# A change to a kernel

A Trainium2 kernel in Tile for eight cores. Each change is traced through the code before it is run; then its result is given, and at the end why.

## The inputs

From the reference program:

~~~python
D_MODEL = 1024
BATCH = 1
SEQ = 128
DEPTH = 2
DEC_BATCH = 1
DEC_SEQ = 1024
PAST_LEN = 128
GRID_W = 64
N_HEADS = 8
N_KV_HEADS = 2
HEAD_DIM = 64
ATTN_WIDTH = N_HEADS * HEAD_DIM
KV_WIDTH = N_KV_HEADS * HEAD_DIM
CONV_WIDTH = D_MODEL // 4
CONV_GROUPS = 4
CONV_KSIZE = 31
HYENA_WIDTH = D_MODEL // 4
HYENA_ORDER = 2
HYENA_SHORT = 3
HYENA_POS_BANDS = 16
HYENA_POS_DIM = 1 + 2 * HYENA_POS_BANDS
HYENA_FILTER_HIDDEN = 64
HYENA_MIN_DECAY = math.log(1e-2) / 1.5
HYENA_MAX_DECAY = math.log(1e-2) / 0.3
MIX_WIDTH = ATTN_WIDTH + CONV_WIDTH + HYENA_WIDTH
IN_WIDTH = ATTN_WIDTH + 2 * KV_WIDTH + 2 * CONV_WIDTH + (HYENA_ORDER + 1) * HYENA_WIDTH
IN_SPLITS = (ATTN_WIDTH, ATTN_WIDTH + KV_WIDTH, ATTN_WIDTH + 2 * KV_WIDTH,
             ATTN_WIDTH + 2 * KV_WIDTH + 2 * CONV_WIDTH)
FFN_DIM = 2816
FFN_KSIZE = 3
ROPE_BASE = 10000.0
NORM_EPS = 1e-6
Q_BLOCK = 128
kernel_name = "hybrid_conv_gqa_hyena_prefix_dit_step"
~~~

The reference program's inputs, by name, type and shape, before any split over the cores:

~~~text
x_prompt: bfloat16 [1, 128, 1024]
x_sample: bfloat16 [1, 1024, 1024]
cache_k: bfloat16 [1, 2, 128, 2, 64]
cache_v: bfloat16 [1, 2, 128, 2, 64]
c: bfloat16 [1, 1024]
c_ctx: bfloat16 [1024]
norm1: bfloat16 [2, 1024]
norm2: bfloat16 [2, 1024]
w_mod: bfloat16 [2, 1024, 6144]
b_mod: bfloat16 [2, 6144]
w_in: bfloat16 [2, 1024, 2048]
q_norm: bfloat16 [2, 64]
k_norm: bfloat16 [2, 64]
conv_dw_w: bfloat16 [2, 31, 256]
conv_dw_b: bfloat16 [2, 256]
conv_gn_w: bfloat16 [2, 256]
conv_gn_b: bfloat16 [2, 256]
conv_pw_w: bfloat16 [2, 256, 256]
conv_pw_b: bfloat16 [2, 256]
hy_short_w: bfloat16 [2, 3, 768]
hy_short_b: bfloat16 [2, 768]
hy_f_w1: bfloat16 [2, 33, 64]
hy_f_b1: bfloat16 [2, 64]
hy_f_w2: bfloat16 [2, 64, 64]
hy_f_b2: bfloat16 [2, 64]
hy_f_w3: bfloat16 [2, 64, 1024]
hy_f_b3: bfloat16 [2, 1024]
hy_freq: bfloat16 [2, 64]
hy_bias: bfloat16 [2, 2, 256]
w_o: bfloat16 [2, 1024, 1024]
ffn_w_up: bfloat16 [2, 1024, 5632]
ffn_dw_w: bfloat16 [2, 3, 5632]
ffn_dw_b: bfloat16 [2, 5632]
ffn_w_down: bfloat16 [2, 2816, 1024]
final_norm: bfloat16 [1024]
~~~

## The kernel

This version passes the check below. Parts that the changes do not touch are left out, as marked.

~~~python
import math
import numpy as np
import ml_dtypes
from concourse import mybir
import concourse.bass as bass
from concourse.replica_groups import get_cc_xor_peer_info
from concourse.kernels.custom_comms.mesh import tile_mesh_alltoall_device, tile_mesh_allgather_device
AF = mybir.ActivationFunctionType
AL = mybir.AluOpType
AX = mybir.AxisListType
BF = mybir.dt.bfloat16
F32 = mybir.dt.float32
ALL = ("core_a", "core_b", "hbm")
GROUPS = [list(range(8))]
EPS = 1e-6
DBG = None
DBGSET = set()
def dbg(name, ap):
    if DBG is not None and name in DBGSET:
        DBG(name, ap)
def input_shard_spec():
    return {
        "x_prompt": (None, ALL, None),
        "x_sample": (None, ALL, None),
        "cache_k": (None, None, None, "core_a", None),
        "cache_v": (None, None, None, "core_a", None),
        "w_mod": (None, None, ALL),
        "b_mod": (None, ALL),
        "conv_dw_w": (None, None, ALL),
        "conv_dw_b": (None, ALL),
        "hy_bias": (None, None, ALL),
    }
def _constants():
# ... lines 34 to 79 left out
    for q in range(4):
        for h in range(2):
            j = 2 * q + h
            rows = slice(32 * q, 32 * q + 32)
            for k1 in range(1, 8):
                co, si = np.cos(2 * np.pi * j * k1 / 16), np.sin(2 * np.pi * j * k1 / 16)
# ... lines 86 to 92 left out
            for k1 in range(9):
                wgt = (1.0 if k1 in (0, 8) else 2.0) / 2048
                co, si = np.cos(2 * np.pi * j * k1 / 16) * wgt, -np.sin(2 * np.pi * j * k1 / 16) * wgt
                if k1 == 8:
                    w4[0:32, 4, h, cols] = co * I32
                else:
                    g, blk = (k1 - 1, 0) if 1 <= k1 <= 4 else ((k1 - 5, 2) if k1 >= 5 else (3, 2))
                    gr = slice(32 * g, 32 * g + 32)
                    w4[gr, blk, h, cols] = co * I32
                    if k1 != 0:
# ... lines 103 to 126 left out
def kernel(tc, ins, outs):
    nc = tc.nc
    V, A, P, T, SY = nc.vector, nc.scalar, nc.gpsimd, nc.tensor, nc.sync
    pid_sy = SY.partition_id()
    pid_p = P.partition_id()
    C = _constants()
    CD = {k: nc.inline_tensor(v, name="cst_" + k) for k, v in C.items()}
    def bc(ap, dim, n):
        shp = list(ap.shape)
        shp.insert(dim, n)
        return ap.unsqueeze(dim).to_broadcast(shp)
# ... lines 138 to 140 left out
    wp_ = es.enter_context(tc.sbuf_pool(name="wts", bufs=1))
    ap_ = es.enter_context(tc.sbuf_pool(name="act", bufs=1))
    pp = es.enter_context(tc.psum_pool(name="ps", bufs=2))
    def S2_tile():
        return pp.tile([128, 2, 512], F32, name="S", tag="S", bufs=2)
    def mm_tile():
        return pp.tile([128, 512], F32, name="mm", tag="mm", bufs=4)
    def mm_tile_bf():
        return pp.tile([128, 1024], BF, name="mmb", tag="mm", bufs=4)
    def cload(name, shape, dt, eng, src):
        t = cp.tile(shape, dt, name="c_" + name)
        eng.dma_start(out=t[:], in_=src)
        return t
    fpool = tc.sbuf_pool(name="startup", bufs=1)
    fp = fpool.__enter__()
    xs = fp.tile([128, 1024], BF, name="xs_in")
    xp = fp.tile([16, 1024], BF, name="xp_in")
    SY.dma_start(out=xs[:], in_=ins["x_sample"][0])
    SY.dma_start(out=xp[:], in_=ins["x_prompt"][0])
    stg = fp.tile([84, 128], BF, name="stg")
    A.dma_start(out=stg[0:8], in_=ins["c"][0].rearrange("(k p) -> k p", p=128))
    A.dma_start(out=stg[8:16], in_=ins["c_ctx"][:].rearrange("(k p) -> k p", p=128))
    c1 = cload("c1", [128, 384], BF, SY, CD["c1"][:, :])
    ident, ones, blk = c1[:, 0:128], c1[:, 128:256], c1[:, 256:384]
    def load_wmod(l):
        ws = []
        src = ins["w_mod"][l].rearrange("(k p) n -> p k n", p=128)
        for h in range(2):
            w = wp_.tile([128, 8, 2, 256], BF, name=f"wmod{l}", tag="up", bufs=4)
            wv = w[:].rearrange("p k a b -> p (k a b)")[:, 0 : 4 * 768].rearrange("p (k n) -> p k n", k=4)
            for j in range(2):
                SY.dma_start(out=wv[:, 2 * j : 2 * j + 2], in_=src[:, 4 * h + 2 * j : 4 * h + 2 * j + 2])
            ws.append(wv)
        return ws
    def load_win(l, gate=None, cgate=None):
        src = ins["w_in"][l].rearrange("(k p) n -> p k n", p=128)
        wq = wp_.tile([128, 8, 768], BF, name="wqkv")
        wc = wp_.tile([128, 8, 1280], BF, name="wch", tag="wch")
        def load(t, c, n, lo, k0=0):
            st = 4 if n == 256 else 2
            return [SY.dma_start(out=t[:, k : k + st, c : c + n], in_=src[:, k : k + st, lo : lo + n]) for k in range(k0, 8, st)]
        load(wq, 512, 256, 512)
        if gate is not None:
            V.tensor_copy(wq[0:1, 0, 0:1], gate)
        first = load(wq, 0, 512, 0)[0]
        if cgate is not None:
            V.tensor_copy(wc[0:1, 0, 512:513], cgate)
        with tc.issue_after(first.ins):
# ... lines 189 to 193 left out
    def load_wo(l, gate):
        w = ins["w_o"][l]
        t = wp_.tile([128, 8, 1280], BF, name="wo", tag="wch")[:].rearrange("p a b -> p (a b)")
# ... lines 197 to 206 left out
    def load_up(l, g):
        t = wp_.tile([128, 8, 2, 256], BF, name="up", tag="up", bufs=4)
        src = ins["ffn_w_up"][l].rearrange("(k p) n -> p k n", p=128)
        for a in range(2):
            for k in (0, 4):
                SY.dma_start(out=t[:, k : k + 4, a], in_=src[:, k : k + 4, 2816 * a + 256 * g : 2816 * a + 256 * (g + 1)])
        return t
    def load_dn(l, g):
        t = wp_.tile([128, 2, 1024], BF, name="dn", tag="dn", bufs=4)
        for f in range(2):
            SY.dma_start(out=t[:, f], in_=ins["ffn_w_down"][l][256 * g + 128 * f : 256 * g + 128 * f + 128])
        return t
    def prefetch(l):
        return {g: load_up(l, g) for g in range(4)}, {g: load_dn(l, g) for g in range(4)}
    wmod = {0: load_wmod(0)}
    ua, ub = [wp_.tile([128, 8, 2, 256], BF, name="sinbuf", tag="up", bufs=4)[:].rearrange("p k a b -> p (k a b)").bitcast(F32) for _ in range(2)]
# ... lines 223 to 225 left out
    A.dma_start(out=zt, in_=CD["z"][:, :])
    fw1_b = fp.tile([33, 2, 64], BF, name="fw1_b")
    P.dma_start(out=fw1_b[:], in_=ins["hy_f_w1"].rearrange("l z f -> z l f"))
    fw2_b = fp.tile([128, 64], BF, name="fw2_b")
    P.dma_start(out=fw2_b[:], in_=ins["hy_f_w2"].rearrange("l a b -> (l a) b"))
    hv_b = cp.tile([128, 3], BF, name="hv_b")
    for i, nm in enumerate(("hy_f_b1", "hy_f_b2", "hy_freq")):
        P.dma_start(out=hv_b[:, i : i + 1], in_=ins[nm].rearrange("l (f o) -> (l f) o", o=1))
# ... lines 234 to 242 left out
        A.dma_start(out=stg[r0 : r0 + n], in_=src)
    for hh in range(2):
        P.dma_start(out=stg[80:82, 64 * hh : 64 * hh + 64], in_=ins["q_norm"][:, :])
        P.dma_start(out=stg[82:84, 64 * hh : 64 * hh + 64], in_=ins["k_norm"][:, :])
    core = cp.tile([128, 800], F32, name="core")
    P.dma_start(out=core[:], in_=CD["core"][bass.ds(pid_p, 1)].rearrange("o p t -> (o p) t"))
    rot, cs, dec = core[:, 0:128], core[:, 128:416].rearrange("p (a t) -> p a t", a=2), core[:, 416:800]
    o_dwb, o_sw, o_sb, o_b3, o_hb = 62, 64, 82, 88, 96
    stv = cp.tile([100, 32], BF, name="stv")
    P.dma_start(out=stv[0:62], in_=ins["conv_dw_w"].rearrange("l k c -> (l k) c"))
    P.dma_start(out=stv[62:64], in_=ins["conv_dw_b"][:, :])
    P.dma_start(out=stv[64:82].rearrange("q (o c) -> q o c", o=1), in_=ins["hy_short_w"].rearrange("l k (a r c) -> (l k a) r c", a=3, r=8)[:, bass.ds(pid_p, 1), :])
    P.dma_start(out=stv[82:88].rearrange("q (o c) -> q o c", o=1), in_=ins["hy_short_b"].rearrange("l (a r c) -> (l a) r c", a=3, r=8)[:, bass.ds(pid_p, 1), :])
    P.dma_start(out=stv[88:96].rearrange("q (o c) -> q o c", o=1), in_=ins["hy_f_b3"].rearrange("l (a r c) -> (l a) r c", a=4, r=8)[:, bass.ds(pid_p, 1), :])
    P.dma_start(out=stv[96:100], in_=ins["hy_bias"].rearrange("l o c -> (l o) c"))
    fw3 = cp.tile([128, 4, 1, 32], BF, name="fw3")
    P.dma_start(out=fw3[:], in_=ins["hy_f_w3"].rearrange("l f (g r c) -> (l f) g r c", g=4, r=8)[:, :, bass.ds(pid_p, 1), :])
    epst = cp.tile([128, 1], F32, name="epst")
    V.memset(epst[:], EPS)
    identh = cp.tile([128, 128], BF, name="identh")
    P.tensor_scalar(out=identh[:], in0=ident, scalar1=0.5, scalar2=None, op0=AL.mult)
    onr = cp.tile([128, 128], BF, name="onr")
    P.memset(onr[:], 1.0)
    pt = mm_tile_bf()
    T.transpose(pt[:, 0:16], stg[0:16], ident[0:16, 0:16])
    scl = cp.tile([128, 8, 2], BF, name="scl")
    A.activation(scl[:].rearrange("p k c -> p c k"), pt[:, 0:16].rearrange("p (c k) -> p c k", c=2), AF.Silu)
    x = ap_.tile([128, 8, 144], F32, name="x")
    pt = mm_tile_bf()
    for k in range(8):
        T.transpose(pt[:, 128 * k : 128 * k + 128], xs[:, 128 * k : 128 * k + 128], ident)
    V.tensor_copy(x[:, :, 0:128], pt[:].rearrange("p (k t) -> p k t", k=8))
    pt = mm_tile_bf()
    for k in range(8):
        T.transpose(pt[:, 16 * k : 16 * k + 16], xp[:, 128 * k : 128 * k + 128], ident[0:16, 0:16])
    V.tensor_copy(x[:, :, 128:144], pt[:, 0:128].rearrange("p (k t) -> p k t", k=8))
    pt = mm_tile_bf()
    T.transpose(pt[:, 0:84], stg[:], ident[0:84, 0:84])
    vec = cp.tile([128, 68], F32, name="vec")
    V.tensor_copy(vec[:], pt[:, 16:84])
    nrm = vec[:, 0:40].rearrange("p (n k) -> p n k", k=8)
    bmod = vec[:, 40:52].rearrange("p (l i) -> p l i", l=2)
    gnv = vec[:, 52:64].rearrange("p (w l h) -> p w l h", w=3, l=2)
    gnh = cp.tile([128, 2, 2, 2], F32, name="gnh")
    V.tensor_scalar(out=gnh[:], in0=gnv[:, 0:2], scalar1=0.5, scalar2=None, op0=AL.mult)
    qkn = cp.tile([128, 2, 2], F32, name="qkn")
    V.tensor_scalar(out=qkn[:, 0], in0=vec[:, 64:66], scalar1=0.125, scalar2=None, op0=AL.mult)
    V.tensor_copy(qkn[:, 1], vec[:, 66:68])
    def modulation(l):
        ps = mm_tile()
        for i in range(6):
            for k in range(8):
                T.matmul(ps[:, 2 * i : 2 * i + 2], wmod[l][k // 4][:, k % 4, 128 * i : 128 * i + 128], scl[:, k, :], start=(k == 0), stop=(k == 7))
        mine = cp.tile([128, 6, 2], F32, name=f"modmine{l}")
        V.tensor_tensor(out=mine[:], in0=ps[:, 0:12].rearrange("p (i c) -> p i c", c=2), in1=bc(bmod[:, l], 2, 2), op=AL.add)
        allm = cp.tile([128, 8, 12], F32, name=f"modall{l}")
        tile_mesh_allgather_device(tc, allm[:], mine[:].rearrange("p i c -> p (i c)"), "R p f -> S p R f", replica_groups=GROUPS)
        return allm[:].rearrange("p r (i c) -> p (r i) c", c=2)
    def mod_scales(l, mv):
        A12 = cp.tile([128, 2, 8, 2], F32, name=f"A12_{l}")
        for j, kd in enumerate((1, 4)):
            V.scalar_tensor_tensor(
                out=A12[:, j], in0=mv[:, 8 * kd : 8 * kd + 8], scalar=1.0, in1=bc(nrm[:, 2 * j + l], 2, 2), op0=AL.add, op1=AL.mult
            )
        return A12
    junk = cp.tile([128, 4], F32, name="junk")
    def preload(func, after):
        with tc.issue_after(after.ins):
            A.activation(junk[:, 0:1], epst[:], func)
    nrm_last = [None]
    def keep_warm(n, rhs):
        ps = mm_tile()
        cols = 1
        for d in rhs.shape[1:]:
            cols *= d
        for _ in range(n):
            T.matmul(ps[:, 0:cols], ident, rhs, start=True, stop=True)
    def norm_stats(xt, warm=0):
        sq = ap_.tile([128, 8, 144], BF, name="sq", tag="sq")
        ps = mm_tile()
        for k0, k1 in ((0, 4), (4, 7), (7, 8)):
            A.activation(sq[:, k0:k1], xt[:, k0:k1], AF.Square)
            for k in range(k0, k1):
                T.matmul(ps[:, 0:144], ones, sq[:, k], start=(k == 0), stop=(k == 7))
        if warm:
            keep_warm(warm, sq[:, 5:8].rearrange("p k t -> p (k t)"))
        rs = ap_.tile([128, 144], F32, name="rs")
        A.activation(rs[:], ps[:, 0:144], AF.Sqrt, bias=epst[:])
        return rs
    def norm_rs(xt, Aa, Bb, outs_sp, edge=None, rs=None, warm=0):
        early = rs is not None
        rs = rs or norm_stats(xt, warm)
        xn = ap_.tile([128, 8, 144], F32, name="xn", tag="xn")
        if Bb is None:
            V.tensor_tensor(out=xn[:], in0=xt[:], in1=bc(Aa, 2, 144), op=AL.mult)
        else:
            for c, sl in ((0, slice(0, 128)), (1, slice(128, 144))):
                V.tensor_tensor(out=xn[:, :, sl], in0=xt[:, :, sl], in1=bc(Aa[:, :, c], 2, 128 if c == 0 else 16), op=AL.mult)
        if not early:
            V.reciprocal(rs[:], rs[:])
        if edge is not None:
            for c, sl in ((0, slice(0, 128, 127)), (1, slice(128, 144, 15))):
                V.tensor_tensor(out=edge[0][:, :, 2 * c : 2 * c + 2], in0=xn[:, :, sl], in1=bc(rs[:, sl], 1, 8), op=AL.mult)
            V.tensor_tensor(
                out=edge[1].rearrange("p k (c e) -> p k c e", c=2), in0=edge[0].rearrange("p k (c e) -> p k c e", c=2), in1=bc(Bb, 3, 2), op=AL.add
            )
        for h in range(2):
            ks = slice(4 * h, 4 * h + 4)
            if Bb is None:
                V.tensor_tensor(out=outs_sp[:, ks], in0=xn[:, ks], in1=bc(rs[:], 1, 4), op=AL.mult)
                continue
            V.tensor_tensor(out=xn[:, ks], in0=xn[:, ks], in1=bc(rs[:], 1, 4), op=AL.mult)
            for c, sl in ((0, slice(0, 128)), (1, slice(128, 144))):
                nrm_last[0] = V.tensor_tensor(
                    out=outs_sp[c][:, ks], in0=xn[:, ks, sl], in1=bc(Bb[:, ks, c], 2, 128 if c == 0 else 16), op=AL.add
                ).ins
        return xn
    mods = {0: modulation(0)}
    A12s = {}
    rs0 = norm_stats(x)
    V.reciprocal(rs0[:], rs0[:])
    hv = cp.tile([128, 4], F32, name="hv")
    V.tensor_scalar(out=hv[:, 0:1], in0=hv_b[:, 2:3], scalar1=1.0 / (2 * math.pi), scalar2=None, op0=AL.mult)
    for i in range(2):
        V.tensor_tensor(out=hv[:, 1 + i : 2 + i], in0=hv[:, 0:1], in1=hv_b[:, i : i + 1], op=AL.mult)
    V.tensor_copy(fw1, fw1_b[:].rearrange("z l f -> z (l f)"))
    V.memset(fw2, 0.0)
    for h in range(2):
        V.tensor_copy(fw2[64 * h : 64 * h + 64, 64 * h : 64 * h + 64], fw2_b[64 * h : 64 * h + 64])
    hid2 = cp.tile([128, 1152], BF, name="hid2")
    MAGIC = 12582912.0
    def sin_chunk(lhsT, rhs, bcol, o, w, ci):
        sl = slice(384 * ci, 384 * ci + 384)
        ps = mm_tile()
        T.matmul(ps[:, 0:384], lhsT, rhs[:, sl], start=True, stop=True)
        y, r = w[:, sl], rbuf[ci]
        A.activation(y, ps[:, 0:384], AF.Identity, scale=hv[:, 0:1], bias=hv[:, bcol : bcol + 1])
        V.tensor_scalar(out=r, in0=y, scalar1=MAGIC, scalar2=MAGIC, op0=AL.add, op1=AL.subtract)
        V.tensor_tensor(out=y, in0=y, in1=r, op=AL.subtract)
        A.activation(o[:, sl], y, AF.Sin, scale=6.283185)
    for ci in range(2):
        sin_chunk(fw1, zt, 1, hid1, hid1, ci)
    win, wing = load_win(0, mods[0][0:1, 0, 0:1])
    with tc.issue_after(wing):
        c2 = cload("c2", [128, 3776], BF, SY, CD["c2"][:, :])
        w1 = c2[:, 0:1472].rearrange("p (h n) -> p h n", h=2)
        mf = c2[:, 1472:3776].rearrange("p (k z b) -> p k z b", k=9, z=2)
        ckd = cp.tile([128, 2, 2, 64], BF, name="ckd")
        cvv = cp.tile([128, 2, 65], BF, name="cvv")
        P.memset(cvv[:, :, 64:65], 1.0)
        SY.dma_start(out=ckd[:, :, 0], in_=ins["cache_k"][0].rearrange("l t o d -> t l (o d)"))
        SY.dma_start(out=cvv[:, :, 0:64], in_=ins["cache_v"][0].rearrange("l t o d -> t l (o d)"))
        c3 = cload("c3", [128, 4768], BF, SY, CD["c3"][:, :])
        ei = c3[:, 0:3456].rearrange("p (k n) -> p k n", k=9)
        w4 = c3[:, 3456:4736].rearrange("p (b h m) -> p b h m", b=5, h=2)
        wpp = c3[:, 4736:4768]
        pww = cp.tile([128, 2, 2, 256], BF, name="pww")
        for l in range(2):
            SY.dma_start(out=pww[:, l], in_=ins["conv_pw_w"][l].rearrange("(h p) n -> p h n", p=128))
        wmod[1] = load_wmod(1)
    fpool.__exit__(None, None, None)
    v32 = cp.tile([128, 100], F32, name="v32")
    def make_v32(after):
        sb4 = ap_.tile([100, 4, 32], BF, name="sb4")
        with tc.issue_after(after):
            V.tensor_copy(sb4[:], bc(stv[:], 1, 4))
        pt = mm_tile_bf()
        T.transpose(pt[:, 0:100], sb4[:].rearrange("p a c -> p (a c)"), ident[0:100, 0:100])
        V.tensor_copy(v32[:], pt[:, 0:100])
    def dft_s1(u, po):
        pa = mm_tile()
        pb = mm_tile()
        for h in range(2):
            T.matmul(pa[:, 0:480], u[:, 128 * h : 128 * h + 128], w1[:, h, 0:480], start=(h == 0), stop=(h == 1))
        for h in range(2):
            T.matmul(pb[:, 0:256], u[:, 128 * h : 128 * h + 128], w1[:, h, 480:736], start=(h == 0), stop=(h == 1))
        T.matmul(pb[:, 256:288], u[0:32, po : po + 128], ident[0:32, 0:32], start=True, stop=True)
        a = ap_.tile([128, 768], BF, name="dftA", tag="dftA", bufs=2)
        A.copy(a[:, 0:480], pa[:, 0:480])
        V.tensor_copy(a[:, 480:768], pb[:, 0:288])
        return a
    def pair(a, s):
        return a[:, 672 + 32 * s : 768].rearrange("p (x c) -> p x c", c=32)[:, :: (2 - s), :]
    KA, KB = {}, {}
    for o in range(2):
        KA[o] = cp.tile([128, 2, 7, 2, 32], BF, name=f"KA{o}")
        KB[o] = cp.tile([128, 2, 2, 2, 64], BF, name=f"KB{o}")
    def ffront(l, o):
        fl = []
        for d in range(2):
            ps = mm_tile()
            g = 2 * o + d
            lw = fw3[64 * l : 64 * l + 64, g, 0, :]
            for q in range(4):
                T.matmul(ps[32 * q : 32 * q + 32, 0:256], lw, hid2[64 * l : 64 * l + 64, 256 * q : 256 * q + 256], start=True, stop=True)
                T.matmul(ps[32 * q : 32 * q + 32, 256:384], lw, hid2[64 * l : 64 * l + 64, 1024:1152], start=True, stop=True)
            f = ap_.tile([128, 384], F32, name=f"filt{d}", tag=f"filt{d}")
# ... lines 440 to 445 left out
        fe = ap_.tile([128, 384], BF, name="fe", tag=f"fe{o}")
        fo = ap_.tile([128, 384], BF, name="fo", tag=f"fo{o}")
        V.tensor_tensor(out=fe[:], in0=fl[0][:], in1=fl[1][:], op=AL.add)
        V.tensor_tensor(out=fo[:], in0=fl[0][:], in1=fl[1][:], op=AL.subtract)
        return fe, fo
    def fdft(f):
        fe, fo = f
        ae = dft_s1(fe, 256)
        ao = dft_s1(fo, 256)
        return ae, ao
# ... lines 456 to 469 left out
        ka, kb = KA[o], KB[o]
# ... lines 471 to 475 left out
        V.tensor_scalar(out=ka[:, 1, :, 1], in0=ka[:, 1, :, 0], scalar1=-1.0, scalar2=None, op0=AL.mult)
# ... lines 477 to 479 left out
        V.tensor_scalar(out=kb[:, 1, :, 1], in0=kb[:, 1, :, 0], scalar1=-1.0, scalar2=None, op0=AL.mult)
    def fback(o, f):
        fspec(o, fdft(f))
    upk = ap_.tile([128, 286 + 62], BF, name="upk")
    hpk = ap_.tile([128, 3, 390], BF, name="hpk")
    halo = ap_.tile([128, 10, 8, 4], BF, name="halo")
# ... lines 486 to 488 left out
    ones_col = cp.tile([128, 8, 1], BF, name="ones_col")
    P.memset(ones_col[:], 1.0)
    for l in range(2):
# ... lines 492 to 495 left out
        hbuf = mx.tile([128, 4608], BF, name="hbuf", tag="PT", bufs=2)
        hT = hbuf[:, 0:1152].rearrange("p (k t) -> p k t", k=8)
        hL = hbuf[:, 1152:2304].rearrange("p (k t) -> p k t", k=8)
        xn = norm_rs(x, A12[:, 0], mv[:, 0:8], (hT[:, :, 0:128], hT[:, :, 128:144]), rs=rs0 if l == 0 else None, warm=9)
        for h in range(2):
            ks = slice(4 * h, 4 * h + 4)
            for c, sl in ((0, slice(0, 128)), (1, slice(128, 144))):
                P.tensor_tensor(out=xn[:, ks, sl], in0=xn[:, ks, sl], in1=bc(mv[:, ks, c], 2, 128 if c == 0 else 16), op=AL.add)
            hlo = P.tensor_tensor(out=hL[:, ks], in0=xn[:, ks], in1=hT[:, ks], op=AL.subtract)
        if l == 0:
            with tc.issue_after(nrm_last[0]):
# ... lines 507 to 521 left out
        for b in range(2):
            for hx in range(2):
                for m in (2 * b, 2 * b + 1):
                    for k in range(8):
                        T.matmul(
                            qs[:, b, 144 * (m % 2) : 144 * (m % 2) + 144],
                            wq[:, k, 128 * m : 128 * m + 128],
                            (hL if hx else hT)[:, k],
                            start=(hx == 0 and m % 2 == 0 and k == 0),
                            stop=(hx == 1 and m % 2 == 1 and k == 7),
                        )
        sendA = mx.tile([128, 8, 354], BF, name="sendA", tag="sendA")
        sendVp = mx.tile([16, 8, 64], BF, name="sendVp")
        kvp = mx.tile([16, 256], BF, name="kvp")
        P.memset(sendA[:, :, 352:354], 1.0)
        V.tensor_copy(
            sendA[:, :, 288:352].rearrange("p (h s) d -> p h s d", h=2), bc(vp[:, 0:128].rearrange("p (h d) -> p h d", h=2), 2, 4)
        )
        A.copy(kvp[:, 128:256], vp[0:16, 128:256])
        P.tensor_copy(sendVp[:].rearrange("p (h s) d -> p h s d", h=2), bc(kvp[:, 128:256].rearrange("p (h d) -> p h d", h=2), 2, 4))
        f5 = mx.tile([128, 4608], BF, name="f5", tag="PT", bufs=2)
        f5v = lambda i: f5[:, 1440 * i : 1440 * i + 1440].bitcast(F32).rearrange("p (a t) -> p a t", a=5)
# ... lines 544 to 554 left out
        rqf = rq[:].rearrange("p a t -> p (a t)")
        A.activation(rqf[:, 576:720], msk[:, 0:144], AF.Ln, bias=epst[:])
        A.activation(rqf[:, 0:576].rearrange("p (a b) -> p a b", a=2), ms[:, :, 0:288], AF.Ln, bias=epst[:])
        rqi = A.activation(rqf, rqf, AF.Exp, scale=-0.5)
        qn = f5v(1)
        qnf = qn[:].rearrange("p a t -> p (a t)")
        V.tensor_scalar(out=qnf[:, 576:720], in0=kp[:, 0:144], scalar1=qkn[:, 1, l : l + 1], scalar2=None, op0=AL.mult)
# ... lines 562 to 569 left out
        sendH = mx.tile([96, 8, 144], BF, name="sendH")
# ... lines 571 to 581 left out
        recvH = mx.tile([96, 8, 144], BF, name="recvH")
# ... lines 583 to 591 left out
        qb = f5v(2)
        V.tensor_tensor(out=qa[:], in0=qn[:], in1=bc(cs[:, 0], 1, 5), op=AL.mult)
        V.tensor_tensor(out=qb[:, 4], in0=rpk[:, 0:144], in1=cs[:, 1], op=AL.mult)
        V.tensor_tensor(
            out=qb[:, 0:4].rearrange("p (a b) t -> p a b t", a=2),
            in0=rp[:, :, 0:288].rearrange("p a (b t) -> p a b t", b=2),
            in1=bc(bc(cs[:, 1], 1, 2), 1, 2),
            op=AL.mult,
        )
        V.tensor_tensor(out=qa[:], in0=qa[:], in1=qb[:], op=AL.add)
        V.tensor_tensor(out=qa[:], in0=qa[:], in1=rq[:], op=AL.mult)
        kr = mx.tile([128, 144], BF, name="kr")
# ... lines 604 to 608 left out
        for hh in range(2):
            for d in range(2):
                (V if d else P).tensor_copy(sendA[64 * d : 64 * d + 64, 4 * hh : 4 * hh + 4, 144:288], bc(kr[64 * hh : 64 * hh + 64], 1, 4))
        pk = mm_tile_bf()
        T.transpose(pk[0:16, 0:128], kr[:, 128:144], ident)
        V.tensor_copy(kvp[:, 0:128], pk[0:16, 0:128])
        recvA = mx.tile([128, 8, 354], BF, name="recvA")
        recvVp = mx.tile([128, 64], BF, name="recvVp")
        kvg = ap_.tile([128, 256], BF, name="kvg")
        sg = mx.tile([128, 288], F32, name="sg", tag="gnr")
        with tc.issue_after(rqi.ins):
            A.activation(sg[:], gp[:, 0:288], AF.Tanh, scale=0.5)
        sendU = mx.tile([32, 8, 144], BF, name="sendU", tag="su")[:].rearrange("p a b -> p (a b)")[:, 0:1024].rearrange("p (a b) -> p a b", a=8)
        sendUp = mx.tile([32, 8, 16], BF, name="sendUp")
        capv = cap[:, 0:288].rearrange("p (h t) -> p h t", h=2)
        sgv = sg[:].rearrange("p (h t) -> p h t", h=2)
        recvU = mx.tile([32, 8, 144], BF, name="recvU", tag="ru")[:].rearrange("p a b -> p (a b)")[:, 0:1024]
        recvUp = mx.tile([32, 128], BF, name="recvUp")
        tile_mesh_alltoall_device(tc, recvH[:], sendH[:], replica_groups=GROUPS)
        tile_mesh_alltoall_device(tc, recvA[:], sendA[:], replica_groups=GROUPS)
        dg = mx.tile([128, 31, 128], BF, name="diag")
        with tc.issue_after(hlo.ins):
            P.tensor_tensor(out=dg[:], in0=bc(identh[:], 1, 31), in1=bc(v32[:, 31 * l : 31 * l + 31], 2, 128), op=AL.mult)
        if l == 0:
            with tc.issue_after(hlo.ins):
                P.tensor_copy(ckd[:, :, 1], ckd[:, :, 0])
            ckT = cp.tile([128, 2, 128], BF, name="ckT")
# ... lines 636 to 639 left out
        sendM = mx.tile([96, 8, 144], BF, name="sendM")
        hs = mx.tile([128, 3, 388], BF, name="hs")
        ht = mx.tile([128, 388], BF, name="ht", tag="hyu2")
        ht1 = mx.tile([128, 388], BF, name="ht1")
        hy = {"u": hs[:, 0]}
        def hcopy(a):
            cpy = V.tensor_copy if a == 0 else A.copy
            rows = slice(32 * a, 32 * a + 32)
            for q in range(4):
                pr = slice(32 * q, 32 * q + 32)
                cpy(hpk[pr, a, 1:257].rearrange("p (r t) -> p r t", r=2), recvH[rows, 2 * q : 2 * q + 2, 0:128])
            cpy(hpk[0:32, a, 259:387].rearrange("p (r t) -> p r t", r=8), recvH[rows, :, 128:144])
        def hhalo(a0, a1, eng):
            for q in range(1, 4):
                p0, p1 = slice(32 * q - 32, 32 * q), slice(32 * q, 32 * q + 32)
                eng.tensor_copy(hpk[p1, a0:a1, 0:1], hpk[p0, a0:a1, 256:257])
                eng.tensor_copy(hpk[p0, a0:a1, 257:258], hpk[p1, a0:a1, 1:2])
        def hshort(a):
            wcol = lambda k: v32[:, o_sw + 9 * l + 3 * k + a : o_sw + 9 * l + 3 * k + a + 1]
            bcol = v32[:, o_sb + 3 * l + a : o_sb + 3 * l + a + 1]
            tv = ht if a == 0 else ht1
            V.tensor_scalar(out=hs[:, a], in0=hpk[:, a, 0:388], scalar1=wcol(0), scalar2=bcol, op0=AL.mult, op1=AL.add)
            for k in (1, 2):
                V.tensor_scalar(out=tv[:], in0=hpk[:, a, k : k + 388], scalar1=wcol(k), scalar2=None, op0=AL.mult)
                V.tensor_tensor(out=hs[:, a], in0=hs[:, a], in1=tv[:], op=AL.add)
        def h_s1(o):
            hy["a"] = dft_s1(hy["u"], 258)
        def h_s2(o):
            a = hy["a"]
            x1 = mm_tile()
            for k1 in range(1, 8):
                b = (k1 - 1) * 96
                oc = (k1 - 1) * 64
                T.matmul(x1[:, oc : oc + 64], mf[:, k1, 0], a[:, b + 32 : b + 96], start=True, stop=False)
                T.matmul(x1[:, oc : oc + 64], mf[:, k1, 1], a[:, b : b + 64], start=False, stop=True)
            x2 = mm_tile()
            for s, k1 in ((0, 0), (1, 8)):
                for z in range(2):
                    T.matmul(x2[:, 128 * s + 64 * z : 128 * s + 64 * z + 64], mf[:, k1, z], pair(a, s), start=True, stop=True)
            p1 = mx.tile([128, 2, 448], BF, name="hyp1")
            p2 = mx.tile([128, 2, 256], BF, name="hyp2")
            V.tensor_tensor(out=p1[:], in0=bc(x1[:, 0:448], 1, 2), in1=KA[o][:].rearrange("p z k y c -> p z (k y c)"), op=AL.mult)
            V.tensor_tensor(out=p2[:], in0=bc(x2[:, 0:256], 1, 2), in1=KB[o][:].rearrange("p z s y c -> p z (s y c)"), op=AL.mult)
            hy["p"] = p1, p2
        def h_s3(o):
            p1, p2 = hy["p"]
            def terms(k1, prompt=False):
                if 1 <= k1 <= 7:
                    b = (k1 - 1) * 64
                    return [p1[:, 0, b : b + 32], p1[:, 1, b + 32 : b + 64], p1[:, 0, b + 32 : b + 64], p1[:, 1, b : b + 32]]
                b = (0 if k1 == 0 else 128) + (32 if prompt else 0)
                return [p2[:, 0, b : b + 32], p2[:, 1, b + 64 : b + 96], p2[:, 0, b + 64 : b + 96], p2[:, 1, b : b + 32]]
            b1 = mm_tile()
            b2 = mm_tile()
            for half, ks in ((0, (1, 2, 3, 4)), (1, (5, 6, 7, 0))):
                for ti in range(4):
                    for g, k1 in enumerate(ks):
                        rhs = ei[:, k1, 128:384] if ti < 2 else ei[:, k1, 0:256]
                        T.matmul(b1[32 * g : 32 * g + 32, 256 * half : 256 * half + 256], terms(k1)[ti], rhs, start=(ti == 0), stop=(ti == 3))
            for ti in range(4):
                for g, (k1, pm) in enumerate(((8, False), (0, True), (8, True))):
                    rhs = ei[:, k1, 128:256] if ti < 2 else ei[:, k1, 0:128]
                    T.matmul(b2[32 * g : 32 * g + 32, 0:128], terms(k1, pm)[ti], rhs, start=(ti == 0), stop=(ti == 3))
            bs1 = mx.tile([128, 512], BF, name="hyb1")
            bs2 = mx.tile([96, 128], BF, name="hyb2")
# ... lines 705 to 707 left out
        def h_s4(o):
# ... lines 709 to 717 left out
            yt = mx.tile([128, 388], F32, name="hyy")
            V.scalar_tensor_tensor(out=yt[:, 0:256], in0=u[:, 0:256], scalar=hbc, in1=yp[:, 0:256], op0=AL.mult, op1=AL.add)
            V.scalar_tensor_tensor(out=yt[0:32, 258:386], in0=u[0:32, 258:386], scalar=hbc[0:32], in1=yp[0:32, 258:386], op0=AL.mult, op1=AL.add)
            if o == 0:
                u2 = mx.tile([128, 388], BF, name="hyu2", tag="hyu2")
# ... lines 723 to 726 left out
        def h_s4a():
            h_s4(1)
        def h_s4b():
            yt = hy["y"]
            for q in range(4):
                pr = slice(32 * q, 32 * q + 32)
                P.tensor_tensor(
                    out=sendM[64:96, 2 * q : 2 * q + 2, 0:128],
                    in0=yt[pr, 0:256].rearrange("p (r t) -> p r t", r=2),
                    in1=hs[pr, 2, 0:256].rearrange("p (r t) -> p r t", r=2),
                    op=AL.mult,
                )
            P.tensor_tensor(
                out=sendM[64:96, :, 128:144],
                in0=yt[0:32, 258:386].rearrange("p (r t) -> p r t", r=8),
                in1=hs[0:32, 2, 258:386].rearrange("p (r t) -> p r t", r=8),
                op=AL.mult,
            )
        cv_ = {}
        def c_copy():
            for q in range(4):
                lo, hi = max(0, 256 * q - 15), min(1024, 256 * q + 271)
                A.copy(upk[32 * q : 32 * q + 32, lo - (256 * q - 15) : hi - (256 * q - 15)], recvU[:, lo:hi])
                lo, hi = max(0, 32 * q - 15), min(128, 32 * q + 47)
                V.tensor_copy(upk[32 * q : 32 * q + 32, 286 + lo - (32 * q - 15) : 286 + hi - (32 * q - 15)], recvUp[:, lo:hi])
        def c_mm(i0, i1):
            if i0 == 0:
                cv_["ps"] = mm_tile()
            for i in range(i0, i1):
                cps = cv_["ps"][:, 0:288].rearrange("p (r t) -> p r t", r=2)
                T.matmul(cps[:, :, 0:128], dg[:, i, :], upk[:, i : i + 256].rearrange("p (r t) -> p r t", r=2), start=(i == 0), stop=False)
                T.matmul(cps[:, :, 128:144], dg[:, i, :], upk[:, 286 + i : 318 + i].rearrange("p (r t) -> p r t", r=2), start=False, stop=(i == 30))
        def c_send():
            cps = cv_["ps"]
            sendV2 = mx.tile([32, 8, 144], BF, name="sendV2", tag="su")
            for q in range(4):
                pr = slice(32 * q, 32 * q + 32)
                A.activation(
                    sendV2[:, 2 * q : 2 * q + 2, :],
                    cps[pr, 0:288].rearrange("p (r t) -> p r t", r=2),
                    AF.Identity,
                    bias=v32[pr, o_dwb + l : o_dwb + l + 1],
                )
            cv_["r"] = mx.tile([32, 8, 144], BF, name="recvV2", tag="ru")
            tile_mesh_alltoall_device(tc, cv_["r"][:], sendV2[:], replica_groups=GROUPS)
        nmx = mx.tile([128, 2, 8], F32, name="nmx")
        dmx = ap_.tile([128, 8, 144], BF, name="sq", tag="sq")
        def kt(i):
            return recvA[:, i, 144:272] if i < 8 else ckT[:, l]
        def vt(i):
            return recvA[:, i, 288:353] if i < 8 else cvv[:, l]
        def p_cache(h):
            sc = mm_tile()
            for t in range(4):
                T.matmul(sc[:, 128 * t : 128 * t + 128], recvA[:, 4 * h + t, 0:128], ckT[:, l], start=True, stop=True)
            V.tensor_reduce(out=nmx[:, 1, 4 * h : 4 * h + 4], in_=sc[:].rearrange("p (t s) -> p t s", t=4), axis=AX.X, op=AL.max, negate=True)
        def p_max(t):
            sc = S2_tile()
            T.matmul(sc[:, 0, :], recvA[:, t, 0:128], recvA[:, 0:4, 144:272], start=True, stop=True)
            T.matmul(sc[:, 1, :], recvA[:, t, 0:128], recvA[:, 4:8, 144:272], start=True, stop=True)
            V.tensor_reduce(out=nmx[:, 0, t : t + 1], in_=sc[:].rearrange("p a b -> p (a b)"), axis=AX.X, op=AL.max, negate=True)
        def p_diag(h):
            nmb = mx.tile([128, 4], F32, name="nmb", bufs=2)
            V.tensor_tensor(out=nmb[:], in0=nmx[:, 0, 4 * h : 4 * h + 4], in1=nmx[:, 1, 4 * h : 4 * h + 4], op=AL.min)
            for t in range(4):
                V.tensor_scalar(out=dmx[:, 4 * h + t, 0:128], in0=ident, scalar1=nmb[:, t : t + 1], scalar2=None, op0=AL.mult)
        at = {}
        steps = [(h, i) for h in range(2) for i in range(9)]
        def sp(j):
            st = S2_tile()
            pair_ = steps[2 * j : 2 * j + 2]
            for b, (h, i) in enumerate(pair_):
                if i == 0:
                    at["p", h] = mx.tile([128, 4608], BF, name="PT", tag="PT", bufs=2)[:].rearrange("p (i q) -> p i q", i=9)
                T.matmul(st[:, b], kt(i), recvA[:, 4 * h : 4 * h + 4, 0:128], start=True, stop=False)
                T.matmul(st[:, b], onr[:], dmx[:, 4 * h : 4 * h + 4, 0:128], start=False, stop=True)
            (h0, i0), (h1, i1) = pair_
            if h0 == h1:
                A.activation(at["p", h0][:, i0 : i0 + 2], st[:], AF.Exp)
            else:
                A.activation(at["p", h0][:, i0], st[:, 0], AF.Exp)
                A.activation(at["p", h1][:, i1], st[:, 1], AF.Exp)
        def pv(j):
            for h, i in steps[2 * j : 2 * j + 2]:
                a_pv(h, i)
        def a_pv(h, i):
            if i == 0:
                at["o", h] = mm_tile()
            for t in range(4):
                T.matmul(
                    at["o", h][:, 65 * t : 65 * t + 65], at["p", h][:, i, 128 * t : 128 * t + 128], vt(i), start=(i == 0 and t == 0), stop=(i == 8 and t == 3)
                )
        def a_out(h):
            pov = at["o", h][:, 0:260].rearrange("p (t d) -> p t d", t=4)
            rr = mx.tile([128, 4], F32, name="rr", bufs=2)
            V.reciprocal(rr[:], pov[:, :, 64])
            ot = mx.tile([128, 4, 64], BF, name="ot", bufs=2)
            V.tensor_tensor(out=ot[:], in0=pov[:, :, 0:64], in1=bc(rr[:], 2, 64), op=AL.mult)
            at["t", h] = ot
        def a_send(h):
            ot = at["t", h]
            oT = mm_tile_bf()
            for t in range(4):
                T.transpose(oT[0:64, 128 * t : 128 * t + 128], ot[:, t], ident)
            return A.copy(sendM[0:64, 4 * h : 4 * h + 4, 0:128], oT[0:64, 0:512].rearrange("p (r t) -> p r t", r=4))
        def q_max():
            qpc = mx.tile([128, 128], BF, name="qpc")
            P.tensor_copy(qpc[:].rearrange("p (r t) -> p r t", r=8), recvA[:, :, 128:144])
            sc = mm_tile()
            T.matmul(sc[:, 0:128], qpc[:], recvA[:, :, 272:288], start=True, stop=True)
            nb = mx.tile([128, 1], F32, name="nb")
            V.tensor_reduce(out=nb[:], in_=sc[:, 0:128], axis=AX.X, op=AL.max, negate=True)
            at["prob"] = mx.tile([128, 128], BF, name="prob")
            at["ss"] = mx.tile([128, 1], F32, name="ss")
            A.activation(at["prob"][:], sc[:, 0:128], AF.Exp, bias=nb[:], accum_out=at["ss"][:])
        def q_tr():
            pta = mm_tile_bf()
            T.transpose(pta[:, 0:128], at["prob"][:], ident)
            at["pT"] = mx.tile([128, 128], BF, name="probT")
            V.tensor_copy(at["pT"][:], pta[:, 0:128])
        def q_pv():
            po = mm_tile()
            T.matmul(po[:, 0:64], at["pT"][:], recvVp[:], start=True, stop=True)
            rr = mx.tile([128, 1], F32, name="rrp")
            V.reciprocal(rr[:], at["ss"][:])
            at["otp"] = mx.tile([128, 64], BF, name="otp")
            V.tensor_scalar(out=at["otp"][:], in0=po[:, 0:64], scalar1=rr[:], scalar2=None, op0=AL.mult)
        def q_send():
            oT = mm_tile_bf()
            T.transpose(oT[0:64, 0:128], at["otp"][:], ident)
            A.copy(sendM[0:64, :, 128:144], oT[0:64, 0:128].rearrange("p (r t) -> p r t", r=8))
        gn = {}
        def g_mean():
            cv = mx.tile([128, 2, 144], BF, name="cv", tag="cv")
            for s in range(4):
                V.tensor_copy(cv[32 * s : 32 * s + 32], cv_["r"][:, s::4, :])
            gn["cv"] = cv
        def g_mean2():
            cvf = gn["cv"][:].rearrange("p h t -> p (h t)")
            mu = mm_tile()
            T.matmul(mu[:, 0:288], blk, cvf, start=True, stop=True)
            gn["d"] = mx.tile([128, 288], F32, name="gnd")
            V.tensor_tensor(out=gn["d"][:], in0=cvf, in1=mu[:, 0:288], op=AL.subtract)
            gn["q"] = mx.tile([128, 288], BF, name="gnq")
            V.tensor_tensor(out=gn["q"][:], in0=gn["d"][:], in1=gn["d"][:], op=AL.mult)
        def g_var():
            va = mm_tile()
            T.matmul(va[:, 0:288], blk, gn["q"][:], start=True, stop=True)
            dd = gn["d"]
            w = ap_.tile([128, 8, 144], F32, name="xn", tag="xn")[:].rearrange("p k t -> p (k t)")
            v, y, t = w[:, 0:288], w[:, 288:576], w[:, 576:864]
            I32 = mybir.dt.int32
            V.tensor_scalar(out=v, in0=va[:, 0:288], scalar1=EPS, scalar2=None, op0=AL.add)
            yield
            V.tensor_scalar(out=t.bitcast(I32), in0=v.bitcast(I32), scalar1=1, scalar2=None, op0=AL.logical_shift_right)
            yield
            V.tensor_scalar(out=y.bitcast(I32), in0=t.bitcast(I32), scalar1=-1.0, scalar2=1597463007.0, op0=AL.mult, op1=AL.add)
            V.tensor_scalar(out=v, in0=v, scalar1=-0.5, scalar2=None, op0=AL.mult)
            yield
            for _ in range(2):
                V.tensor_tensor(out=t, in0=y, in1=y, op=AL.mult)
                yield
                V.tensor_tensor(out=t, in0=t, in1=v, op=AL.mult)
                yield
                V.scalar_tensor_tensor(out=y, in0=t, scalar=1.5, in1=y, op0=AL.add, op1=AL.mult)
                yield
            V.tensor_tensor(out=dd[:], in0=dd[:], in1=y, op=AL.mult)
            yield
            for h in range(2):
                V.tensor_scalar(
                    out=dd[:, 144 * h : 144 * h + 144],
                    in0=dd[:, 144 * h : 144 * h + 144],
                    scalar1=gnh[:, 0, l, h : h + 1],
                    scalar2=gnh[:, 1, l, h : h + 1],
                    op0=AL.mult,
                    op1=AL.add,
                )
            while True:
                yield
        def g_act():
            dd = gn["d"]
            gn["r"] = mx.tile([128, 288], F32, name="gnr", tag="gnr")
            A.activation(gn["r"][:], dd[:], AF.Tanh)
        def g_act2():
            dd, gr = gn["d"], gn["r"]
            gn["u"] = mx.tile([128, 2, 144], BF, name="cu")
            V.scalar_tensor_tensor(out=gn["u"][:].rearrange("p h t -> p (h t)"), in0=gr[:], scalar=1.0, in1=dd[:], op0=AL.add, op1=AL.mult)
        def g_pw():
            pwp = mm_tile()
            for m in range(2):
                for h in range(2):
                    T.matmul(pwp[:, 144 * m : 144 * m + 144], pww[:, l, h, 128 * m : 128 * m + 128], gn["u"][:, h], start=(h == 0), stop=(h == 1))
            gn["o"] = mx.tile([128, 2, 144], BF, name="cvo", tag="cv")
            for m in range(2):
                V.tensor_scalar(out=gn["o"][:, m], in0=pwp[:, 144 * m : 144 * m + 144], scalar1=gnv[:, 2, l, m : m + 1], scalar2=None, op0=AL.add)
        with tc.manual_schedule(engines={mybir.EngineType.PE, mybir.EngineType.Activation, mybir.EngineType.DVE, mybir.EngineType.Pool}):
            keep_warm(9, c1[:, 0:384])
            for s in range(4):
                pr = slice(32 * s, 32 * s + 32)
                V.scalar_tensor_tensor(out=sendU[:, s::4, :], in0=sgv[pr, :, 0:128], scalar=1.0, in1=capv[pr, :, 0:128], op0=AL.add, op1=AL.mult)
                V.scalar_tensor_tensor(out=sendUp[:, s::4, :], in0=sgv[pr, :, 128:144], scalar=1.0, in1=capv[pr, :, 128:144], op0=AL.add, op1=AL.mult)
            hcopy(0)
            hhalo(0, 1, V)
            hshort(0)
            if l == 1:
                h_s1(0)
            tile_mesh_alltoall_device(tc, recvU.rearrange("p (r t) -> p r t", r=8), sendU, replica_groups=GROUPS)
            tile_mesh_alltoall_device(tc, recvUp[:].rearrange("p (r t) -> p r t", r=8), sendUp[:], replica_groups=GROUPS)
            tile_mesh_alltoall_device(tc, recvVp[:], sendVp[:], "R t S d -> S (R t) d", replica_groups=GROUPS)
            tile_mesh_allgather_device(tc, kvg[:], kvp[:], "R t d -> S (R t) d", replica_groups=GROUPS)
            p_cache(0)
            if l == 0:
                p_max(0)
                fback(0, ff0[0])
                h_s1(0)
            h_s2(0)
            if l == 1:
                p_max(0)
            hcopy(1)
            hcopy(2)
            hhalo(1, 3, V)
            p_max(1)
            h_s3(0)
            c_copy()
            hshort(1)
            p_max(2)
            wo, wog = load_wo(l, kvg[0:1, 0:1])
            if l == 0:
                with tc.issue_after(wog):
                    pre = prefetch(0)
            ups, dns = pre
            h_s4(0)
            c_mm(0, 12)
            p_max(3)
            p_diag(0)
            if l == 0:
                fback(1, ff0[1])
                with tc.issue_after(wog):
                    stf = []
                    for ll in range(2):
                        st = ap_.tile([44, 4, 128], BF, name="stf", tag=f"filt{ll}")
                        SY.dma_start(out=st[:, 0:3], in_=ins["ffn_dw_w"][ll].rearrange("k (f p) -> f k p", p=128))
                        SY.dma_start(out=st[:, 3], in_=ins["ffn_dw_b"][ll].rearrange("(f p) -> f p", p=128))
                        stf.append(st)
            h_s1(1)
            q_max()
            p_cache(1)
            c_mm(12, 20)
            sp(0)
            q_tr()
            p_max(4)
            h_s2(1)
            c_mm(20, 31)
            c_send()
            q_pv()
            p_max(5)
            sp(1)
            pv(0)
            q_send()
            p_max(6)
            h_s3(1)
            if l == 0:
                mods[1] = modulation(1)
            sp(2)
            g_mean()
            g_mean2()
            pv(1)
            p_max(7)
            h_s4a()
            p_diag(1)
            sp(3)
            pv(2)
            sp(4)
            gv = g_var()
            for _ in range(5):
                next(gv)
            hshort(2)
            h_s4b()
            pv(3)
            sp(5)
            for _ in range(5):
                next(gv)
            pv(4)
            a_out(0)
            for _ in range(4):
                next(gv)
            sp(6)
            pv(5)
            sp(7)
            pv(6)
            sp(8)
            a_send(0)
            pv(7)
            g_act()
            pv(8)
            a_out(1)
            g_act2()
            last_act = a_send(1)
            g_pw()
            keep_warm(5, c1[:, 0:384])
        cvo = gn["o"]
        if l == 0:
            fwv = cp.tile([128, 2, 4, 44], F32, name="fwv")
            pt = mm_tile_bf()
            for ll in range(2):
                for k in range(4):
                    T.transpose(pt[:, 176 * ll + 44 * k : 176 * ll + 44 * k + 44], stf[ll][:, k], ident[0:44, 0:44])
            V.tensor_copy(fwv[:].rearrange("p l k f -> p (l k f)"), pt[:, 0:352])
        recvM = mx.tile([128, 8, 354], BF, name="recvM", tag="sendA")[0:96].rearrange("p a b -> p (a b)")[:, 0:1152].rearrange("p (a b) -> p a b", a=8)
        tile_mesh_alltoall_device(tc, recvM, sendM[:], replica_groups=GROUPS)
        woah, woc = wo
        def bigps(N):
            a, b = S2_tile(), mm_tile()
            return lambda m: a[:, m // 3, N * (m % 3) : N * (m % 3) + N] if m < 6 else b[:, N * (m - 6) : N * (m - 6) + N]
        mo = bigps(144)
        for m in range(8):
            for h in range(2):
                T.matmul(mo(m), woc[:, h, 128 * m : 128 * m + 128], cvo[:, h], start=(h == 0), stop=False)
            for r in range(8):
                T.matmul(mo(m), woah[:, r, 128 * m : 128 * m + 128], recvM[:, r], start=False, stop=(r == 7))
        def residual(ps, N, p0, gkind):
            tp = ap_.tile([128, 8, 16], F32, name="resp")
            for m in range(8):
                A.activation(tp[:, m], ps(m)[:, p0 : p0 + 16], AF.Copy, scale=mv[:, 8 * gkind + m, 1:2])
            for m in range(8):
                if m == 4:
                    V.tensor_tensor(out=x[:, :, 128:144], in0=x[:, :, 128:144], in1=tp[:], op=AL.add)
                V.scalar_tensor_tensor(
                    out=x[:, m, 0:128], in0=ps(m)[:, 0:128], scalar=mv[:, 8 * gkind + m, 0:1], in1=x[:, m, 0:128], op0=AL.mult, op1=AL.add
                )
        residual(mo, 144, 128, 2)
        if l == 0:
            dbg("x1", x[:])
        mixc.__exit__(None, None, None)
        ffc = tc.sbuf_pool(name=f"ffn{l}", bufs=1, reuse_waits="tile")
        fx = ffc.__enter__()
        preload(AF.Sqrt, last_act)
        h2 = fx.tile([128, 8, 148], BF, name="h2")
        edge = fx.tile([128, 8, 4], BF, name="edge")
        edgef = fx.tile([128, 8, 4], F32, name="edgef")
        norm_rs(x, A12[:, 1], mv[:, 24:32], (h2[:, :, 1:129], h2[:, :, 131:147]), (edgef[:], edge[:]), warm=12)
        hmid = halo[:, 1:9].rearrange("p r k e -> p r (k e)")
        tile_mesh_allgather_device(tc, hmid, edge[:].rearrange("p k e -> p (k e)"), "R p f -> S p R f", replica_groups=GROUPS)
        V.tensor_copy(h2[:, :, 0:131:130], halo[:, bass.ds(pid_v, 1)].rearrange("p o k e -> p (o k) e")[:, :, 1:4:2])
        V.tensor_copy(h2[:, :, 129:148:18], halo[:, bass.ds(pid_v + 2, 1)].rearrange("p o k e -> p (o k) e")[:, :, 0:3:2])
        if l == 0:
            dbg("h2", h2[:])
        for g in range(4, 11):
            ups[g] = load_up(l, g)
        for g in range(4, 11):
            dns[g] = load_dn(l, g)
        SY.dma_start(out=outs[2][0, l].rearrange("t h d -> t (h d)"), in_=kvg[:, 0:128])
        SY.dma_start(out=outs[3][0, l].rearrange("t h d -> t (h d)"), in_=kvg[:, 128:256])
        if l == 0:
            with tc.issue_after(wog):
                win, _ = load_win(1, cgate=h2[0:1, 0, 0:1])
            pre = prefetch(1)
        act = fx.tile([128, 22, 146], BF, name="actv")
        for g in range(11):
            if l == 0 and 2 <= g < 8:
                with tc.issue_after(gate_pe), tc.issue_after(gate_v):
                    o, stage = divmod(g - 2, 3)
                    if stage == 0:
                        fst = ffront(1, o)
                    elif stage == 1:
                        fst = fdft(fst)
                    else:
                        fspec(o, fst)
            up = ups[g]
# ... lines 1096 to 1100 left out
            u8 = fx.tile([128, 4, 148], BF, name="u8", bufs=3)
            A.copy(u8[:].rearrange("p (a b) t -> p a (b t)", a=2), ps[:, :, 0:296])
            t0 = fx.tile([128, 4, 146], BF, name="t0", bufs=3)
            t1 = fx.tile([128, 4, 146], BF, name="t1", bufs=3)
            t2 = fx.tile([128, 4, 146], BF, name="t2", bufs=3)
# ... lines 1106 to 1117 left out
        for f in range(22):
            for m in range(8):
                T.matmul(
                    dp(m), dns[f // 2][:, f % 2, 128 * m : 128 * m + 128], act[:, f], start=(f == 0 and m % 3 == 0), stop=(f == 21 and m in (2, 5, 7))
                )
        preload(AF.Sqrt, last_act)
# ... lines 1124 to 1129 left out
    yb = fx.tile([128, 8, 144], BF, name="yb")
    norm_rs(x, nrm[:, 4], None, yb)
    NP = 4
    W = 1024 // NP
    ys = [fx.tile([128, W], BF, name=f"ys{q}") for q in range(NP)]
    yp_ = fx.tile([16, 1024], BF, name="yp")
    for h in range(2):
# ... lines 1137 to 1139 left out
        for q in range(NP // 2):
            (V.tensor_copy if h else A.copy)(ys[h * NP // 2 + q][:], pt[:, W * q : W * q + W])
    pt = mm_tile_bf()
    for k in range(8):
        T.transpose(pt[0:16, 128 * k : 128 * k + 128], yb[:, k, 128:144], ident)
    A.copy(yp_[:], pt[0:16])
    yall = [fx.tile([128, 8, W], BF, name=f"yall{q}") for q in range(NP)]
    yallp = fx.tile([128, 1024], BF, name="yallp")
    land = yall + [yallp]
    with tc.collective(replica_groups=GROUPS, shared_outs=[t[:] for t in land], sems=NP + 1) as cc:
        for arm in tc.SwitchCoreId([mybir.EngineType.Pool]):
            r = arm.logical % 8
            to_first = get_cc_xor_peer_info(arm.logical, r, node_id_4=arm.node_id_4)
            for q in range(NP + 1):
                dst, src = (yall[q][:, r], ys[q][:]) if q < NP else (yallp[16 * r : 16 * r + 16], yp_[:])
                cc.remote_dma(
                    dst, src, remote_sem=cc.sems[q], pid=to_first.peer_pid, routing_id=to_first.peer_routing_id, dma_engine_mask=to_first.peer_dma_mask
# ... lines 1157 to 1168 left out
~~~

## The check

Each version is built for the chip and then run in the instruction-level simulator with its race detector on. The run must end, and the outputs must be finite and agree with the reference within bounds. A version can fail by a data race, a semaphore race, a deadlock, NaN or inf, wrong values, a read of memory that it has not written, or a refusal by the build. The simulator fills memory that was never written with NaN and refuses most reads of bytes that still belong to an earlier tile. Tile gives a tile its slot at its first write; tiles of one tag take their slots in the order in which the code first writes them, while other ready work may be reordered; a deadlock over slots is found when the kernel is built.

## Change 1, to the kernel above

~~~diff
--- before.py
+++ after.py
@@ -338,20 +338,29 @@
         else:
             for c, sl in ((0, slice(0, 128)), (1, slice(128, 144))):
                 V.tensor_tensor(out=xn[:, :, sl], in0=xt[:, :, sl], in1=bc(Aa[:, :, c], 2, 128 if c == 0 else 16), op=AL.mult)
-        if not early:
-            V.reciprocal(rs[:], rs[:])
+        ri = rs
         if edge is not None:
+            rse = ap_.tile([128, 4], F32, name="rse")
             for c, sl in ((0, slice(0, 128, 127)), (1, slice(128, 144, 15))):
-                V.tensor_tensor(out=edge[0][:, :, 2 * c : 2 * c + 2], in0=xn[:, :, sl], in1=bc(rs[:, sl], 1, 8), op=AL.mult)
-            V.tensor_tensor(
+                V.reciprocal(rse[:, 2 * c : 2 * c + 2], rs[:, sl])
+            for c, sl in ((0, slice(0, 128, 127)), (1, slice(128, 144, 15))):
+                P.tensor_tensor(out=edge[0][:, :, 2 * c : 2 * c + 2], in0=xn[:, :, sl], in1=bc(rse[:, 2 * c : 2 * c + 2], 1, 8), op=AL.mult)
+            P.tensor_tensor(
                 out=edge[1].rearrange("p k (c e) -> p k c e", c=2), in0=edge[0].rearrange("p k (c e) -> p k c e", c=2), in1=bc(Bb, 3, 2), op=AL.add
             )
+        if not early:
+            V.reciprocal(ri[:], rs[:])
         for h in range(2):
             ks = slice(4 * h, 4 * h + 4)
             if Bb is None:
-                V.tensor_tensor(out=outs_sp[:, ks], in0=xn[:, ks], in1=bc(rs[:], 1, 4), op=AL.mult)
+                V.tensor_tensor(out=outs_sp[:, ks], in0=xn[:, ks], in1=bc(ri[:], 1, 4), op=AL.mult)
                 continue
-            V.tensor_tensor(out=xn[:, ks], in0=xn[:, ks], in1=bc(rs[:], 1, 4), op=AL.mult)
+            V.tensor_tensor(out=xn[:, ks], in0=xn[:, ks], in1=bc(ri[:], 1, 4), op=AL.mult)
+            if h == 0 and not early:
+                for k in range(4):
+                    for c, sl in ((0, slice(0, 128)), (1, slice(128, 144))):
+                        A.activation(outs_sp[c][:, k], xn[:, k, sl], AF.Identity, bias=Bb[:, k, c : c + 1])
+                continue
             for c, sl in ((0, slice(0, 128)), (1, slice(128, 144))):
                 nrm_last[0] = V.tensor_tensor(
                     out=outs_sp[c][:, ks], in0=xn[:, ks, sl], in1=bc(Bb[:, ks, c], 2, 128 if c == 0 else 16), op=AL.add
@@ -974,6 +983,7 @@
             c_mm(12, 20)
             sp(0)
             q_tr()
+            hshort(2)
             p_max(4)
             h_s2(1)
             c_mm(20, 31)
@@ -1000,7 +1010,6 @@
             gv = g_var()
             for _ in range(5):
                 next(gv)
-            hshort(2)
             h_s4b()
             pv(3)
             sp(5)
~~~

### Trace

1. The diff, hunk by hunk.
 - `norm_rs`, head: the early in-place `V.reciprocal(rs[:], rs[:])` goes; `ri = rs` is a second name for the same tile; a new fp32 tile `rse` [128, 4] from `ap_` takes reciprocals of four columns of `rs`.
 - `norm_rs`, edge: the three edge operations move from V to P, reading `xn`, `rse`, `Bb`, writing `edge[0]`, `edge[1]`.
 - `norm_rs`, body: the in-place reciprocal now stands after the edge block; for `h == 0 and not early`, eight `A.activation(..., AF.Identity, bias=...)` replace two V additions.
 - Schedule: `hshort(2)` moves from after the first five `next(gv)` to between `q_tr()` and `p_max(4)`; it touches `hpk[:, 2]`, `hs[:, 2]`, `ht1`, `v32`.

2. Callers of `norm_rs`. Layer 0 mixing passes `rs=rs0`, so `early` is true, and `edge` is None. Layer 1 mixing has `early` false, no edge. Both FFN norms have `early` false with an edge. The final norm has `Bb` None, `early` false. Does any path use an uninverted `rs`? Early: `V.reciprocal(rs0[:], rs0[:])` ran before, and `ri` names that tile. Other paths: `V.reciprocal(ri[:], rs[:])` runs ahead of the `h` loop. Each path inverts exactly once.

3. Edge columns. c = 0: `slice(0, 128, 127)` picks columns 0 and 127 into `rse[:, 0:2]`. c = 1: `slice(128, 144, 15)` picks 128 and 143 into `rse[:, 2:4]`. All four columns of `rse` are written before P reads them. These reads of `rs` come ahead of the in-place inversion in the code, so `rse` holds 1/rs once rather than rs itself. The inversion overwrites `rs` after same-tile reads, a write-after-read that Tile tracks from access history.

4. Shapes on P. `bc(rse[:, 0:2], 1, 8)` is [128, 8, 2], equal to `xn[:, :, sl]` [128, 8, 2] and `edge[0][:, :, 0:2]`. The last operation has [128, 8, 2, 2] on all three operands: `edge[1]` and `edge[0]` split by `(c e)`, and `Bb` = `mv[:, 24:32]` [128, 8, 2] broadcast on dim 3. All lie in SBUF (`ap_`, `fx`, `cp`), so the PSUM ban that the Trainium skill's GPSIMD page states is not met. Mixed fp32 inputs with a bf16 output on P already occur in `hlo`, and three free dims on P occur in the `sendVp` copy. The operand shapes are legal as far as the lines show.

5. P behind P: the third edge operation reads `edgef` that the first two wrote. The GPSIMD page warns that consecutive Pool instructions do not bar one core from another, so that a read of partitions written by another core can be stale. Here every operand starts at partition 0 over 128 partitions, so each core reads its own 16, and the RAW on tile `edgef` is tracked by Tile.

6. Does V overwrite `xn` while P still reads the edge columns? `V.tensor_tensor(out=xn[:, ks], in0=xn[:, ks], in1=bc(ri[:], 1, 4), ...)` rewrites the columns 0, 127, 128, 143 that P reads. Previously both were on V; now they cross engines. Both accesses go through tile `xn`, and Tile emits a semaphore wait for a WAR between P and V. Since P's reads are written earlier in the code, the dependency points the right way. Were it absent, the edge would be scaled twice; it is tracked, so no race follows.

7. The A path. For k = 0: `outs_sp[0][:, 0]` is [128, 128], `xn[:, 0, 0:128]` [128, 128], bias `Bb[:, 0, 0:1]` [128, 1] fp32. Last trip k = 3, c = 1: [128, 16] to [128, 16], bias `Bb[:, 3, 1:2]`. ACTIVATE computes func(scale * in + bias), so Identity gives xn + Bb, the former V sum. The `continue` skips the V additions only for k 0..3; h = 1 writes k 4..7 on V. The eight k planes are all covered for both c. In the FFN call the targets are `h2` columns 1..128 and 131..146; halo copies write 0, 130 and 129, 147 separately.

8. In layer 1 mixing, P then does `out=xn[:, ks, sl], in0=xn[:, ks, sl]` in place, while A reads `xn[:, 0:4]`. Again cross-engine WAR on one tile, ordered by Tile. `hL = xn - hT` needs A's `hT`: a RAW on tile `hbuf`, tracked too. `nrm_last[0]` is still set by the h = 1 additions; its printed use, under `if l == 0`, follows the early call, where both halves go through V.

9. Does `norm_rs` lie in the hand-ordered region? It is called before and after `with tc.manual_schedule(...)`, never inside, so A and P work there is scheduled by dependency. The slot of tag `xn` is next taken by `g_var`, whose first write waits for the readers of the old `xn`; those are all earlier work needing nothing from the manual region. No cycle.

10. `rse` has default tag `rse`, one buffer. First FFN: written by V, read by P. Second FFN: the new tile's first V write waits for those P reads, long done. Its 16 bytes per partition of data are a small growth.

11. `hshort(2)` earlier. Who writes `hpk[:, 2]`? In the hand-ordered region `hcopy(2)` and `hhalo(1, 3, V)`, both before `p_max(1)`, hence before the new place. `tv` is `ht1` for a = 2, not `ht`, so the tag `hyu2` shared with `u2` is not revived. `ht1` was last used by `hshort(1)`, earlier on V. The printed reader of `hs[:, 2]` is `h_s4b`, still later. Part of `h_s4` is left out; its printed part uses `u`, `yp`, `hbc`.

12. Could the move block V in the fixed order? At the new place V waits only for A's `hcopy(2)` and earlier V work. A's queue reaches `hcopy(2)` before `q_max` and `sp(0)`, without needing a V result from after `hshort(2)`. `p_max(4)` then follows on V; its PSUM tile is merely freed later. The `next(gv)` counts are unchanged: 5, 5, 4.

13. Precision: identity has the tightest table budget, 1 ULP, and the output is bf16. Edge values are the same fp32 product and sum, rounded once.

14. Weighing: no step ends in a fault. The riskiest new access is V's in-place rewrite of `xn` behind P's edge reads, closed by Tile's tracking of the tile `xn` in `V.tensor_tensor(out=xn[:, ks], ...)`. The forecast is that the check is met; what remains is unseen builder behaviour.

Verdict before the run: it passes the check (chance of passing: 90 in 100).

### Result

The version passed the check.

## Why change 1 passed

A near version was refused by the build:

~~~text
ValueError: Not enough space for pool "mix0" with 65.9375 kb per partition, max_allocated=0 in MemoryType.SB. There was 65.71875 kb per partition left
Pool allocated at kernel.py:504
~~~

From that version to this one:

~~~diff
--- before.py
+++ after.py
@@ -339,5 +339,5 @@
             for c, sl in ((0, slice(0, 128)), (1, slice(128, 144))):
                 V.tensor_tensor(out=xn[:, :, sl], in0=xt[:, :, sl], in1=bc(Aa[:, :, c], 2, 128 if c == 0 else 16), op=AL.mult)
-        ri = rs if early else ap_.tile([128, 144], F32, name="rsi")
+        ri = rs
         if edge is not None:
             rse = ap_.tile([128, 4], F32, name="rse")
~~~

The place nearest to breaking is SBUF space. The near version gave `norm_rs` a separate tile for the inverse root, `ap_.tile([128, 144], F32, name="rsi")`. That is 144 × 4 = 576 bytes, 0.5625 KiB, on each partition, in `ap_`, a `bufs=1` pool that stays open while pool "mix0" is placed. The message gives 65.9375 KiB wanted and 65.71875 left, a shortage of 0.21875 KiB, 224 bytes. Without that tile about 66.28125 KiB should be left, so "mix0" fits with about 352 bytes over, if no padding enters. The rule, from the message, is that a pool must fit whole in what the pools already open have left.

`ri = rs` also keeps the values right. The in-place `V.reciprocal(ri[:], rs[:])` stands below `V.reciprocal(rse[:, 2 * c : 2 * c + 2], rs[:, sl])`, so the edge columns take the root before it is inverted, and both run on V through one tile. With `early` set, `rs0` was already inverted and the second inversion is skipped. `rse` holds 16 bytes of data per partition, which slot padding may round up, and it is in the near version as well, so it does not enter the difference. V's rewrite of `xn` after P's edge reads is ordered by Tile's dependency on that tile.

On a chip. No chip run of this version is shown, and a pass in the simulator leaves that open.

The trace in hindsight. The forecast was right. Steps 2 and 3 decided the values: one inversion per path, with `rse` taken from `rs` ahead of the in-place reciprocal. Step 6 closed the new P-to-V order on `xn`, and step 12 the earlier `hshort(2)`; the run settles both in the simulator. Space got only step 10's "small growth": 16 bytes of data is right, but the step asked neither what the padded slot takes nor how much was left. The near version shows a margin of about 352 bytes, which the printed lines alone do not give. Steps 8 and 11 touched left-out uses of `nrm_last` and of `h_s4`, and step 11 said so.

To carry over. When a change delays an in-place update so that another engine can read derived values first, check that every early read stands above the update, and that any new tile in a long-lived pool still leaves room for the pools opened after it.
